# A change to a kernel

A Trainium2 kernel in raw Bass. Each change is traced through the code before it is run; then its result is given, and at the end why.

## The inputs

From the reference program:

~~~python
D_MODEL = 1024
BATCH = 1
SEQ = 256
DEPTH = 2
N_MEM = 256
HEAD_DIM = 64
ROPE_THETA = 500000.0
ROPE_FRACTION = 4
RMS_EPS = 1e-6
NEG_INF = -1e30
TINY = 1e-20
DSA_HEADS = 8
DSA_IDX_HEADS = 8
DSA_IDX_DIM = 32
DSA_TOPK = 256
DSA_QBLOCK = 128
MOBA_HEADS = 8
MOBA_BLOCK = 256
MOBA_TOPK = 3
MOBA_QBLOCK = 32
NSA_HEADS = 16
NSA_GROUPS = 4
NSA_CMP_LEN = 32
NSA_CMP_STRIDE = 16
NSA_SEL_LEN = 64
NSA_SEL_TOPK = 16
NSA_WINDOW = 512
NSA_QBLOCK = 32
NSA_FORCE = 1e4
MEM_HEADS = 4
MEM_HEAD_DIM = 128
D_FF = ((8 * D_MODEL + 3 * 256 - 1) // (3 * 256)) * 256
AB_SIZES = (DSA_HEADS * HEAD_DIM, HEAD_DIM, HEAD_DIM, DSA_IDX_HEADS * DSA_IDX_DIM, DSA_IDX_DIM, DSA_IDX_HEADS, MOBA_HEADS * HEAD_DIM, MOBA_HEADS * HEAD_DIM, MOBA_HEADS * HEAD_DIM)
AB_WIDTH = sum(AB_SIZES)
AB_MIX_WIDTH = (DSA_HEADS + MOBA_HEADS) * HEAD_DIM
C_SIZES = (NSA_HEADS * HEAD_DIM,) + (NSA_GROUPS * HEAD_DIM,) * 6 + (NSA_HEADS * 3,)
C_WIDTH = sum(C_SIZES)
C_MIX_WIDTH = NSA_HEADS * HEAD_DIM
def setup_inputs(seed=0):
    out = dict(first_inputs(seed))
    for name, value in second_inputs(seed + 1).items():
        if name != "x":
            out[name + "_2"] = value
    return out
def setup_inputs(seed=0):
    import zlib
    import numpy as np
    out = dict(_drawn_inputs(seed))
    spreads = {}
    factors = {'norm_mem': 8.0,
     'norm_mem_src': 7.384,
     'dsa_q_norm': 8.0,
     'dsa_k_norm': 8.0,
     'moba_q_norm': 8.0,
     'moba_k_norm': 8.0,
     'nsa_q_norm': 8.0,
     'nsa_kcmp_norm': 8.0,
     'nsa_ksel_norm': 8.0,
     'nsa_kwin_norm': 8.0,
     'nsa_cmp_pos_k': 7.731,
     'mem_q_norm': 8.0,
     'mem_k_norm': 8.0,
     'gm_ln_b_2': 20.39,
     'mla_q_norm_g_2': 8.0,
     'mla_kv_norm_g_2': 4.918,
     'hg_norm_g_2': 23.431,
     'ffn_norm_g_2': 3.654,
     'gm_ln_g_2': 8.0,
     'gm_b_s_2': 2.682,
     'ff_conv_b_2': 8.0}
    for name, (base, spread) in spreads.items():
        noise = np.random.default_rng([zlib.crc32(name.encode()), seed]).standard_normal(out[name].shape)
        drawn = base * np.exp(spread * noise) if base else spread * noise
        out[name] = jnp.asarray(drawn.astype(out[name].dtype))
    for name, factor in factors.items():
        out[name] = (out[name] * factor).astype(out[name].dtype)
    return out
~~~

## The kernel

This version passes the check below. Parts that the changes do not touch are left out, as marked.

~~~python
from contextlib import ExitStack
import numpy as np
import concourse.bass as bass
from concourse import mybir
F32 = mybir.dt.float32
I32 = mybir.dt.int32
ALU = mybir.AluOpType
ACT = mybir.ActivationFunctionType
AX_X = mybir.AxisListType.X
P = 128
TOK = 256
TT = TOK // P
D = 1024
DK = D // P
HD = 64
# ... lines 16 to 19 left out
AB_HEADS = 8
IDX_HEADS, IDX_DIM = 8, 32
NSA_HEADS, NSA_GROUPS = 16, 4
CMP_LEN, CMP_STRIDE = 32, 16
N_CMP = (TOK - CMP_LEN) // CMP_STRIDE + 1
# ... lines 25 to 37 left out
HALVES = (slice(0, P), slice(P, TOK))
# ... lines 39 to 68 left out
    for lin in plan:
        lin.tile0, lin.g0 = tile, group
        tile += lin.K * lin.N
        n = {"F": lin.N, "T": 2 * -(-lin.N // 4)}[lin.kind]
        lin.groups = n
# ... lines 74 to 81 left out
PLAN, FREER, TILES = make_plan()
# ... lines 83 to 88 left out
    at, out = 0, {}
# ... lines 90 to 99 left out
NORM_AB = (2 * AB_HEADS + AB_HEADS + 1) * HD
NORM_NSA = (NSA_HEADS + 2 * NSA_GROUPS) * HD
ROWS, NROWS = offsets([("ab", NORM_AB), ("nsa", NORM_NSA), ("kcmp", HD), ("memq0", MEM_DIM), ("memk0", MEM_DIM),
                       ("memq1", MEM_DIM), ("memk1", MEM_DIM), ("mla", MLA_QR + MLA_KVR)])
CONST, NCONST = offsets([("ident", P), ("ones", P), ("freq", 44), ("causal", TT * TOK), ("cmpmask", TT * 16),
# ... lines 105 to 112 stand in the diff
def build(nc, stream, adaw_d, crow_d, xin, memin, cols_d, rows_d, gmrows_d, gmws_d, cmpw_d, consts_d, pos_d, out_d):
    with ExitStack() as ctx:
# ... lines 115 to 121 left out
        rowt = sb("rowt", [P, NORM_AB])
# ... lines 123 to 130 left out
        stat = sb("stat", [P, 7, 56])
# ... lines 132 to 134 left out
        pair56 = ctx.enter_context(nc.psum_tensor("pair56", [P, 2, 512], F32))
        bank7 = ctx.enter_context(nc.psum_tensor("bank7", [P, 512], F32))
        banks = [pair01[:, 0, :], pair01[:, 1, :], *singles, pair56[:, 0, :], pair56[:, 1, :], bank7]
        spair = (pair56, pair01)
        SUMB, SB, TB = 4, (5, 6), (7, 3)
# ... lines 140 to 142 left out
        def sem(name):
            if name not in sems:
                sems[name] = ctx.enter_context(nc.semaphore(name))
            return sems[name]
        def view(at, *shape):
            n = int(np.prod(shape))
            v = arena[:, at:at + n]
            names = "abcde"[:len(shape)]
            if len(shape) > 1:
                v = v.rearrange(f"p ({' '.join(names)}) -> p {' '.join(names)}", **dict(zip(names[:-1], shape)))
            return v
        def col(name, i=0, n=1):
            at = COLS[name][0] + i
            return cols[:, at:at + n]
# ... lines 157 to 159 left out
        ident, ones = const("ident"), const("ones")
# ... lines 161 to 164 left out
        tm = view(TM, TT, 2688)
        qT, qrT, kT, kwT = view(QT, 8, TOK), view(QRT, 8, TOK), view(KT, 8, TOK), view(KWT, 4, TOK)
        oT = view(OT, 8, TOK)
        pb = view(PB, 3, 2, TOK)
        pT = view(PT, 2, 4, P)
        rtmp = view(QT, 4, TT, 44)
# ... lines 171 to 177 stand in the diff
        h1 = view(HID + 4224, 2, NSA_GROUPS, N_CMP)
        kcmp_tm = view(HID + 4352, 2, HD)
        kcmpT = view(HID + 4480, NSA_GROUPS * N_CMP)
        vcmp = view(HID + 4544, NSA_GROUPS, HD)
        blk = view(PB, 2, 2, CMP_LEN, N_CMP)
# ... lines 183 to 198 left out
        HGB = (5, 6, 7, 4)
        hg_lb = view(2048 * 8 + 3584, 8, DK)
        hg_o, hg_o2 = view(2048 * 2, TT, 1024), view(2048 * 3, TT, 1024)
        HG_OB, HG_TB = (3, 2, 5, 6), (7, 4)
# ... lines 203 to 264 left out
        def pair_jobs(c0, n, dst, d0):
            out = []
            for i in range(0, n, 2):
                m = min(2, n - i)
                out.append(dict(srcs=[tm[:, t, c0 + P * (i + j):c0 + P * (i + j + 1)] for j in range(m)
                                      for t in range(TT)], dst=dst[:, d0 + i:d0 + i + m, :]))
            return out
        turn_sets, n_turn = {}, [0]
        def add_turns(name, jobs):
            turn_sets[name] = (n_turn[0], jobs)
            n_turn[0] += len(jobs)
        dupk = view(HID + 1600, TT, 2 * HD)
        dupi = view(HID + 1856, TT, 4 * IDX_DIM)
        dupn = view(OT, TT, 8, 2 * HD)
        dupr = view(HID + 768, TT, 2 * HD)
# ... lines 280 to 294 stand in the diff
        add_turns("mla_a", pair_jobs(0, 2, view(HID, 3, TOK), 0) + [dict(srcs=[tm[:, t, 256:384] for t in range(TT)],
                                                                         dst=view(HID, 3, TOK)[:, 2:3, :])])
        add_turns("mla_kr", [dict(srcs=[dupr[:, t, :] for t in range(TT)], dst=krT.unsqueeze(1))])
        add_turns("mla_qr", pair_jobs(512, 4, qrT, 0))
# ... lines 299 to 329 left out
        def _(pool):
            def rows(n, name, at):
                o, w = ROWS[name]
                pool.dma_start(rowt[:, at:at + w], rows_d[:, o:o + w]).then_inc(sem("rows_in"), 16)
# ... lines 334 to 346 left out
            pool.wait_ge(sem("rows_in"), 16)
            pool.wait_ge(sem("rows_used0"), 1)
            rows(2, "memk0", rows(1, "memq0", 0))
            pool.wait_ge(sem("rows_in"), 48)
            pool.wait_ge(sem("rows_used1"), 1)
            rows(4, "kcmp", rows(3, "nsa", 0))
            pool.wait_ge(sem("rows_in"), 80)
            ada_tiles(0, ADA_T // 2 + ADA_RING)
            pool.wait_ge(sem("hid_free"), 1)
            pool.dma_start(view(HID, 2 * CMP_LEN * HD + 2 * HD), cmpw_d).then_inc(sem("cmpw_in"), 16)
            pool.wait_ge(sem("cmpw_in"), 16)
            pool.wait_ge(sem("rows_used2"), 1)
            rows(6, "memk1", rows(5, "memq1", 0))
            pool.wait_ge(sem("rows_in"), 112)
            pool.wait_ge(sem("rows_used3"), 1)
            rows(7, "mla", 0)
            pool.wait_ge(sem("rows_in"), 128)
# ... lines 364 to 372 left out
        def _(pe):
            seen, released = [0], [0]
            def mm(out, lhsT, rhs, start, stop):
                return nc.tensor.matmul(out, lhsT, rhs, start=start, stop=stop)
# ... lines 377 to 462 left out
            def h_ready(norm, kind="F"):
                base = H_DONE[norm]
                def ready(n, k, i):
                    if kind == "T":
                        n, i = 0, n
                        late = i == 0 and k == 2
                    else:
                        late = i == 0 and n == 1 and k == 2
                    if late and norm not in ("mem0", "mem1"):
                        norm_sum(norm, 1)
                    if n == 0 and i < TT:
                        pe.wait_ge(sem("h_done"), base + DK * i + k + 1)
                return ready
# ... lines 476 to 485 left out
            def turns(name, ready=None, value=1):
                first, jobs = turn_sets[name]
                if ready is not None:
                    pe.wait_ge(sem(ready), value)
                for j, job in enumerate(jobs, first):
                    if j >= 2:
                        pe.wait_ge(sem("turn_copied"), j - 1)
                    for b, src in enumerate(job["srcs"]):
                        last = nc.tensor.transpose(banks[TB[j % 2]][:, b * P:b * P + P], src, ident)
                    last.then_inc(sem("turned"), 1)
# ... lines 496 to 541 left out
            def ffn(i, norm):
                linear(f"up{i}", lambda k: h[:, k, :], h_ready(f"ffn{i}"), head=HEAD)
                linear(f"down{i}", lambda k: hid[:, k, :],
                       lambda n, k, i2: n == 0 and pe.wait_ge(sem("freed_dve"), FREER[PLAN[f"up{i}"].g0 + FT + k][1]),
                       norm=norm)
            def memory(i, norm):
# ... lines 548 to 552 left out
                pe.wait_ge(sem("turn_copied"), turn_sets[f"memq{i}"][0] + 2)
                lin = PLAN[f"memv{i}"]
                pe.wait_ge(sem("freed_dve"), FREER[lin.g0 + lin.groups - 1][1])
                attention(*(U_MEM0, U_MEM1)[i])
                pe.wait_ge(sem("o_read"), (U_MEM0, U_MEM1)[i][1])
                linear(f"memo{i}", lambda k: oT[:, k, :], norm=norm)
            def body():
# ... lines 560 to 616 stand in the diff
                linear("nsa_out", lambda k: oT[:, k, :], norm="mem1")
                memory(1, "ffn1")
                ffn(1, "mix2_0")
                for i in range(LAYERS2):
                    hin = (lambda k: h[:, k, :])
                    if i % 3 == 0:
# ... lines 623 to 625 left out
                        for f in range(GM_INNER // P):
# ... lines 627 to 629 left out
                            for c in range(TT):
                                last = mm(banks[SB[j % 2]][:, c * P:c * P + P], gm_v[:, c, f * P:f * P + P],
                                          gm_ws[:, f // 2, :], True, True)
                            last.then_inc(sem("gm_mix"), 1)
# ... lines 634 to 637 left out
                    elif i % 3 == 1:
# ... lines 639 to 641 left out
                        pe.wait_ge(sem("turn_copied"), turn_sets["mla_a"][0] + 2)
# ... lines 643 to 647 left out
                        pe.wait_ge(sem("turn_copied"), turn_sets["mla_qr"][0] + 2)
                        g = PLAN["mla_v"].g0 + PLAN["mla_v"].groups - 1
                        pe.wait_ge(sem("freed_dve"), FREER[g][1])
                        pe.wait_ge(sem("freed_act"), FREER[PLAN["mla_kn"].g0 + MLA_HEADS - 1][1])
# ... lines 652 to 654 left out
                    else:
                        linear("hg_f", hin, h_ready(f"mix2_{i}"), head=HEAD)
                        linear("hg_q", hin)
                        def level(lv):
                            pe.wait_ge(sem("hg_QK"), lv + 1)
                            n = hg_first[lv]
                            Q, K = (hg_Qs[lv % 2], hg_Ks[lv % 2]) if lv < 8 else (hg_q, hg_k)
# ... lines 662 to 741 left out
        def _(act):
            seq = [0]
            def link(ins):
                seq[0] += 1
                ins.then_inc(sem("act_chain"), 1)
                act.wait_ge(sem("act_chain"), seq[0])
# ... lines 748 to 766 left out
                    act.wait_ge(sem("freed_dve"), FREER[lin.g0 + k][1])
# ... lines 768 to 774 left out
                            act.wait_ge(sem("freed_dve"), FREER[lin.g0 + k][1])
# ... lines 776 to 782 left out
            def turn_copies(name):
                first, jobs = turn_sets[name]
                for j, job in enumerate(jobs, first):
                    act.wait_ge(sem("turned"), j + 1)
                    n = len(job["srcs"])
                    nc.scalar.copy(job["dst"], banks[TB[j % 2]][:, 0:n * P].rearrange("p (a t) -> p a t", t=TOK)
                                   ).then_inc(sem("turn_copied"), 1)
# ... lines 790 to 817 left out
            def roots(before, value, src, n, scale, after):
                act.wait_ge(sem(before), value)
                nc.scalar.activation(src, src, ACT.Sqrt, bias=EPS_COL[0:n], scale=scale).then_inc(sem(after), 1)
# ... lines 821 to 826 left out
            def conv(i):
# ... lines 828 to 839 left out
                def gate(t):
                    act.wait_ge(sem("freed_dve"), FREER[lin.g0 + t][1])
# ... lines 842 to 856 left out
            def body():
# ... lines 858 to 863 left out
                act.wait_ge(sem("angles_done"), 1)
# ... lines 865 to 895 stand in the diff
                squares("mem1")
# ... lines 897 to 899 left out
                for i in range(LAYERS2):
                    if i % 3 == 0:
                        lin = PLAN[f"gm_v{i}"]
                        for q in range(8):
                            act.wait_ge(sem("freed_dve"), FREER[lin.g0 + q][1])
# ... lines 905 to 972 left out
        def _(dve):
            seq = [0]
            def link(ins):
                seq[0] += 1
                ins.then_inc(sem("dve_chain"), 1)
                dve.wait_ge(sem("dve_chain"), seq[0])
# ... lines 979 to 1009 left out
                    add(n, slice(0, TOK)).then_inc(sem("freed_dve"), 1)
# ... lines 1011 to 1023 left out
                            add(n, HALVES[1]).then_inc(sem("freed_dve"), 1)
# ... lines 1025 to 1033 left out
                        V.tensor_copy(dst(n % 2, n // 2 * 512, w), banks[g % 2][:, 0:w]).then_inc(sem("freed_dve"), 1)
                    else:
                        V.tensor_copy(dst(n), banks[g % 2][:, 0:TOK]).then_inc(sem("freed_dve"), 1)
# ... lines 1037 to 1040 left out
                dve.wait_ge(sem("freed_dve"), FREER[lin.g0 + lin.groups - 1][1])
# ... lines 1042 to 1053 left out
            def rotate(src, heads, dim, rot, f0, tmp):
                half = rot // 2
                for t in range(TT):
                    v = src[:, t, :].rearrange("p (h d) -> p h d", d=dim)
                    a, b = v[:, :, 0:half], v[:, :, half:rot]
                    c = rope[:, 0, t, f0:f0 + half].unsqueeze(1).broadcast_to([P, heads, half])
                    s = rope[:, 1, t, f0:f0 + half].unsqueeze(1).broadcast_to([P, heads, half])
                    n = heads * half
                    w = [tmp[:, i * n:(i + 1) * n].rearrange("p (h d) -> p h d", d=half) for i in range(4)]
                    V.tensor_tensor(w[0], a, c, ALU.mult)
                    V.tensor_tensor(w[1], b, s, ALU.mult)
                    V.tensor_tensor(w[2], b, c, ALU.mult)
                    link(V.tensor_tensor(w[3], a, s, ALU.mult))
                    V.tensor_tensor(a, w[0], w[1], ALU.subtract)
                    link(V.tensor_tensor(b, w[2], w[3], ALU.add))
# ... lines 1069 to 1125 left out
                    ins.then_inc(sem("freed_dve"), 1)
# ... lines 1127 to 1137 left out
                                           y[:, 2:TOK], ALU.mult, ALU.add).then_inc(sem("freed_dve"), 1)
                    if t >= FT:
                        dve.wait_ge(sem("freed_dve"), FREER[g][1])
# ... lines 1141 to 1168 left out
            def memory(i):
# ... lines 1170 to 1176 left out
                    dve.wait_ge(sem("freed_dve"), FREER[lin.g0 + lin.groups - 1][1])
# ... lines 1178 to 1189 left out
                dve.wait_ge(sem("rows_in"), 16 * (3 if i == 0 else 7))
# ... lines 1191 to 1194 left out
                V.engine_nop().then_inc(sem("rows_used1" if i == 0 else "rows_used3"), 1)
# ... lines 1196 to 1198 left out
            def body():
                link(V.memset(stat[:, :, :], 0.0))
                V.memset(stat[:, 0, 0:1], EPS).then_inc(sem("eps_done"), 1)
# ... lines 1202 to 1215 left out
                for w, quarter in ((0, 0.25), (1, 0.0)):
                    dst = rtmp[:, w, :, :]
# ... lines 1218 to 1230 left out
                def mem_source(i):
                    for k in range(DK):
# ... lines 1233 to 1241 stand in the diff
                    V.reciprocal(rstd[:, 1, :], rstd[:, 0, :]).then_inc(sem("rstd_read"), 1)
                    dve.wait_ge(sem("rstd_read"), n)
                    for k in range(DK):
# ... lines 1245 to 1301 stand in the diff
                        return
                    for qt in range(TT):
                        ins = V.max(out=top8[:, qt, :], in_=score[:, qt, :])
# ... lines 1305 to 1313 left out
                residual("ab_out", "mem0", col("norm_mem0", 0, DK))
                memory(0)
                mem_source(1)
# ... lines 1317 to 1397 stand in the diff
                memory(1)
                V.engine_nop().then_inc(sem("gm_free"), 1)
# ... lines 1400 to 1406 left out
                for i in range(LAYERS2):
                    gate, gain = fin[:, 0, 0:DK], fin[:, 1, DK:2 * DK]
                    modulation(i, 1)
                    if i % 3 == 0:
# ... lines 1411 to 1425 left out
                        V.engine_nop().then_inc(sem("gm_var"), 1)
# ... lines 1427 to 1448 left out
                        dve.wait_ge(sem("freed_dve"), FREER[lin.g0 + lin.groups - 1][1])
# ... lines 1450 to 1462 left out
                        dve.wait_ge(sem("rows_in"), 16 * 8)
# ... lines 1464 to 1472 left out
                        dve.wait_ge(sem("freed_dve"), FREER[PLAN["mla_qr"].g0 + 1][1])
# ... lines 1474 to 1550 left out
                                          banks[(lin.g0 + g) % 2][:, :]).then_inc(sem("freed_dve"), 1)
# ... lines 1552 to 1620 left out
        lin = PLAN[name]
# ... lines 1622 to 1626 left out
        tiles = w.reshape(k, P, n, P).transpose(0, 2, 1, 3)
# ... lines 1628 to 1635 left out
def constants():
# ... lines 1637 to 1649 left out
    parts = {"ident": np.eye(P), "ones": np.ones((P, P)), "causal": causal, "cmpmask": cmpmask, "cmpvalid": valid,
# ... lines 1651 to 1653 left out
def kernel(**inputs):
    import concourse.bacc as _bacc
    from concourse.bass_utils import run_bass_kernel_spmd as _run
    a = {k: np.asarray(v) for k, v in inputs.items()}
    def cut(w, sizes):
# ... lines 1659 to 1666 stand in the diff
        parts[f"up{i}"], parts[f"down{i}"] = a["ffn_w_in"][i], a["ffn_w_out"][i]
    for i in range(LAYERS2):
        parts[f"cup{i}"], parts[f"cdown{i}"] = a["ff_w_up_2"][i], a["ff_w_down_2"][i]
# ... lines 1670 to 1679 left out
    both = lambda v: np.concatenate([v, v], axis=0)
# ... lines 1681 to 1687 left out
    for i in range(LAYERS2):
        cols[f"mix2_{i}"], cols[f"ffn2_{i}"] = column(a["mix_norm_g_2"][i]), column(a["ffn_norm_g_2"][i])
        cols[f"ada_b{i}"], cols[f"conv_b{i}"] = column(a["ada_b_2"][i]), column(a["ff_conv_b_2"][i])
# ... lines 1691 to 1697 stand in the diff
            "kcmp": a["nsa_kcmp_norm"][0], "memq0": a["mem_q_norm"][0], "memk0": a["mem_k_norm"][0],
            "memq1": a["mem_q_norm"][1], "memk1": a["mem_k_norm"][1],
            "mla": np.concatenate([a["mla_q_norm_g_2"][0], a["mla_kv_norm_g_2"][0]])}
    gmrows = np.stack([row(np.concatenate([a["gm_ln_g_2"][j], a["gm_ln_b_2"][j], a["gm_b_s_2"][j].reshape(-1)]))
# ... lines 1702 to 1705 left out
    pos = np.concatenate([a[n].reshape(TT, P).T for n in ("positions", "positions_2")], axis=1)
# ... lines 1707 to 1724 left out
~~~

## The check

Each version is built for the chip and then run in the instruction-level simulator with its race detector on. The run must end, and the outputs must be finite and agree with the reference within bounds. A version can fail by a data race, a semaphore race, a deadlock, NaN or inf, wrong values, a read of memory that it has not written, or a refusal by the build. The simulator fills memory that was never written with NaN and refuses most reads of bytes that still belong to an earlier tile.

## Change 1, to the kernel above

~~~diff
--- before.py
+++ after.py
@@ -105,8 +105,10 @@
                          ("cmpvalid", TT), ("levels", 8 * P), ("tri", P)])
 CONST_EARLY = CONST["causal"][0]
 GMROW = 2 * GM_INNER + GM_GROUPS * P
-AB_Q, AB_K, AB_BQ, AB_BK, AB_IQ, AB_IK, AB_AV, AB_BV, AB_IW = 0, 512, 576, 1088, 1600, 1856, 1888, 1952, 2464
-NS_Q, NS_KS, NS_KW, NS_KC, NS_VC, NS_VS, NS_VW, NS_G = 0, 1024, 1280, 1536, 1792, 2048, 2304, 2560
+AB_IQ, AB_IK, AB_IW, AB_AV, AB_K, AB_Q, AB_BQ, AB_BK, AB_BV = 0, 256, 288, 384, 448, 512, 1024, 1536, 2048
+NS_KC, NS_VC, NS_Q, NS_KS, NS_KW, NS_VS, NS_VW, NS_G = 0, 256, 512, 1536, 1792, 2048, 2304, 2560
+AB_PARTS = ((AB_K, 9), (AB_BQ, 8), (AB_BK, 8))
+NS_PARTS = ((NS_Q, 8), (NS_Q + 512, 8), (NS_KS, 8))
 HID, TM, QT = 0, 5632, 11008
 QRT, KT, KWT, OT, PB, PT, MEMS = QT + 2048, QT + 4096, QT + 6144, QT + 7168, QT + 9216, QT + 10752, QT + 11776
 ARENA = MEMS + 2 * DK * TOK
@@ -171,7 +173,7 @@
         memT, mT = view(MEMS, DK, TOK), view(MEMS + DK * TOK, DK, TOK)
         selmask = view(HID, TT, TOK)
         score = view(HID + 512, TT, TOK)
-        relu = view(HID + 1024, TT, TOK)
+        relu = view(HID + 2112, 3, 4, TOK)
         top8 = view(HID + 1536, TT, 8)
         w1k, w1v = view(HID, CMP_LEN, HD), view(HID + 2048, CMP_LEN, HD)
         w2 = view(HID + 4096, 2, HD)
@@ -280,15 +282,15 @@
         add_turns("idx", [dict(srcs=[tm[:, t, AB_IQ + P * j:AB_IQ + P * j + P] for j in range(2) for t in range(TT)],
                                dst=qrT[:, 0:2, :]),
                           dict(srcs=[dupi[:, t, :] for t in range(TT)], dst=qrT[:, 2:3, :])])
-        add_turns("ab", pair_jobs(AB_Q, 4, qT, 0) + pair_jobs(AB_BQ, 4, qT, 4)
-                  + [dict(srcs=[dupk[:, t, :] for t in range(TT)], dst=kT[:, 0:1, :])]
-                  + pair_jobs(AB_BK, 4, kT, 1))
+        add_turns("ab0", pair_jobs(AB_Q, 4, qT, 0) + [dict(srcs=[dupk[:, t, :] for t in range(TT)], dst=kT[:, 0:1, :])])
+        add_turns("ab1", pair_jobs(AB_BQ, 4, qT, 4))
+        add_turns("ab2", pair_jobs(AB_BK, 4, kT, 1))
         for i in range(2):
             add_turns(f"memk{i}", pair_jobs(0, 4, kT, 0))
             add_turns(f"memq{i}", pair_jobs(1024, 4, qT, 0))
             if i == 0:
+                add_turns("nsa_c", pair_jobs(NS_KC, 4, qrT, 0))
                 add_turns("nsa_q", pair_jobs(NS_Q, 8, qT, 0))
-                add_turns("nsa_c", pair_jobs(NS_KC, 4, qrT, 0))
                 add_turns("nsa_k", [dict(srcs=[dupn[:, t, g + j, :] for j in range(2) for t in range(TT)],
                                          dst=(kT if g < 4 else kwT)[:, g % 4:g % 4 + 2, :]) for g in range(0, 8, 2)])
                 add_turns("nsa_qr", pair_jobs(NS_Q, 8, qrT, 0))
@@ -560,57 +562,78 @@
                 pe.wait_ge(sem("const_in"), 16)
                 for k in range(DK):
                     norm_part("mix0", k)
-                def memory_norm(group):
+                def idx_batch(b):
+                    if b >= 1:
+                        pe.wait_ge(sem("idx_relu"), 2 * b)
+                    for i in range(2):
+                        for a in range(2):
+                            r = 32 * (2 * (b % 2) + a)
+                            last = mm(banks[SB[a]][:, i * TOK:i * TOK + TOK], qrT[r:r + 32, i, b // 2 * P:b // 2 * P + P],
+                                      qrT[r:r + 32, 2, :], True, True)
+                            if i == 1:
+                                last.then_inc(sem("idx_scores"), 1)
+                def ab_between(group):
                     if group == 1:
                         for k in range(DK):
                             norm_part("mem", k)
-                linear("ab_in", lambda k: h[:, k, :], first_ready, memory_norm)
-                turns("idx", "idx_rope")
-                pe.wait_ge(sem("turn_copied"), turn_sets["idx"][0] + 2)
-                for qt in range(TT):
-                    for hd in range(IDX_HEADS):
-                        j = qt * IDX_HEADS + hd
-                        b = 32 * (hd % 4)
-                        if j >= 2:
-                            pe.wait_ge(sem("idx_read"), j - 1)
-                        mm(banks[SB[j % 2]][:, 0:TOK], qrT[b:b + 32, hd // 4, qt * P:qt * P + P],
-                           qrT[b:b + 32, 2, :], True, True).then_inc(sem("idx_scores"), 1)
-                turns("ab", "ab_rope")
-                pe.wait_ge(sem("turn_copied"), turn_sets["ab"][0] + len(turn_sets["ab"][1]))
-                pe.wait_ge(sem("idx_read"), TT * IDX_HEADS)
+                    if group == 2:
+                        turns("idx", "idx_rope")
+                    if group == 3:
+                        pe.wait_ge(sem("turn_copied"), turn_sets["idx"][0] + 2)
+                    if 3 <= group < 7:
+                        idx_batch(group - 3)
+                    if group in (5, 7, 9):
+                        turns(f"ab{group // 2 - 2}", "ab_rope", group // 2 - 1)
+                linear("ab_in", lambda k: h[:, k, :], first_ready, ab_between)
+                pe.wait_ge(sem("turn_copied"), turn_sets["ab2"][0] + len(turn_sets["ab2"][1]))
+                pe.wait_ge(sem("idx_relu"), 8)
+                lin = PLAN["ab_in"]
+                pe.wait_ge(sem("freed_dve"), FREER[lin.g0 + lin.groups - 1][1])
                 attention(*U_MOBA)
                 attention(*U_DSA)
                 pe.wait_ge(sem("o_read"), U_DSA[1])
                 linear("ab_out", lambda k: oT[:, k, :], norm="mem0")
                 memory(0, "ffn0")
                 ffn(0, "mix1")
-                linear("nsa_in", lambda k: h[:, k, :], h_ready("mix1", "T"))
-                turns("nsa_q", "nsa_normed")
-                turns("nsa_c")
-                turns("nsa_k", "nsa_rope")
-                pe.wait_ge(sem("cmpw_in"), 16)
-                pe.wait_ge(sem("blk_done"), 2)
-                for kv, w1 in enumerate((w1k, w1v)):
-                    for l in range(CMP_LEN):
-                        for e in range(2):
-                            last = mm(banks[e][0:HD, kv * 64:kv * 64 + 2 * N_CMP],
-                                      w1[HD * e:HD * e + HD, l, :], blk[HD * e:HD * e + HD, kv, :, l, :],
-                                      l == 0, l == CMP_LEN - 1)
-                last.then_inc(sem("cmp1_done"), 1)
-                pe.wait_ge(sem("cmp_silu"), 1)
-                mm(banks[1][0:NSA_GROUPS * N_CMP, 128:128 + HD], h1[0:HD, 0, :, :].rearrange("p g n -> p (g n)"),
-                   w2[0:HD, 0, :], True, True)
-                for g in range(NSA_GROUPS):
-                    last = mm(banks[1][0:N_CMP, 192 + g * HD:192 + (g + 1) * HD], h1[0:HD, 1, g, :], w2[0:HD, 1, :],
-                              True, True)
-                last.then_inc(sem("cmp2_done"), 1)
-                pe.wait_ge(sem("kcmp_normed"), 1)
-                mm(banks[0][:, 256:256 + NSA_GROUPS * N_CMP],
-                   kcmp_tm[0:NSA_GROUPS * N_CMP, :, :].rearrange("p a d -> p (a d)"),
-                   ident[0:NSA_GROUPS * N_CMP, 0:NSA_GROUPS * N_CMP], True, True).then_inc(sem("kcmp_turned"), 1)
+                def compress():
+                    pe.wait_ge(sem("cmpw_in"), 16)
+                    pe.wait_ge(sem("blk_done"), 2)
+                    for kv, w1 in enumerate((w1k, w1v)):
+                        for l in range(CMP_LEN):
+                            for e in range(2):
+                                last = mm(banks[SB[e]][0:HD, kv * 64:kv * 64 + 2 * N_CMP],
+                                          w1[HD * e:HD * e + HD, l, :], blk[HD * e:HD * e + HD, kv, :, l, :],
+                                          l == 0, l == CMP_LEN - 1)
+                    last.then_inc(sem("cmp1_done"), 1)
+                def compress_out():
+                    pe.wait_ge(sem("cmp_silu"), 1)
+                    mm(banks[SB[1]][0:NSA_GROUPS * N_CMP, 128:128 + HD],
+                       h1[0:HD, 0, :, :].rearrange("p g n -> p (g n)"), w2[0:HD, 0, :], True, True)
+                    for g in range(NSA_GROUPS):
+                        last = mm(banks[SB[1]][0:N_CMP, 192 + g * HD:192 + (g + 1) * HD], h1[0:HD, 1, g, :],
+                                  w2[0:HD, 1, :], True, True)
+                    last.then_inc(sem("cmp2_done"), 1)
+                def nsa_between(group):
+                    if group == 2:
+                        turns("nsa_c", "freed_dve", FREER[PLAN["nsa_in"].g0 + 1][1])
+                    if group == 4:
+                        compress()
+                    if group == 5:
+                        compress_out()
+                    if group == 7:
+                        pe.wait_ge(sem("kcmp_normed"), 1)
+                        mm(banks[SB[0]][:, 256:256 + NSA_GROUPS * N_CMP],
+                           kcmp_tm[0:NSA_GROUPS * N_CMP, :, :].rearrange("p a d -> p (a d)"),
+                           ident[0:NSA_GROUPS * N_CMP, 0:NSA_GROUPS * N_CMP], True, True).then_inc(sem("kcmp_turned"), 1)
+                        turns("nsa_q", "nsa_normed", 2)
+                    if group == 9:
+                        turns("nsa_k", "nsa_rope")
+                linear("nsa_in", lambda k: h[:, k, :], h_ready("mix1", "T"), nsa_between)
                 turns("nsa_qr", "nsa_q_rope")
                 pe.wait_ge(sem("turn_copied"), turn_sets["nsa_qr"][0] + len(turn_sets["nsa_qr"][1]))
                 pe.wait_ge(sem("kcmp_done"), 1)
+                lin = PLAN["nsa_in"]
+                pe.wait_ge(sem("freed_dve"), FREER[lin.g0 + lin.groups - 1][1])
                 for kind in range(3):
                     attention(*U_NSA[kind])
                 pe.wait_ge(sem("o_read"), U_NSA[2][1])
@@ -865,31 +888,53 @@
                 nc.scalar.activation(rope[:, :, :, :].rearrange("p a t f -> p (a t f)"),
                                      rtmp[:, 0:2, :, :].rearrange("p a t f -> p (a t f)"),
                                      ACT.Sin).then_inc(sem("rope_done"), 1)
-                roots("ab_sums", 1, stat[:, 1, 0:TT * 25], P, 1.0 / HD, "ab_root")
+                def idx_relu(b):
+                    for a in range(2):
+                        act.wait_ge(sem("idx_scores"), 2 * b + a + 1)
+                        if b >= 3:
+                            act.wait_ge(sem("idx_read"), b - 2)
+                        nc.scalar.activation(relu[:, b % 3, 2 * a:2 * a + 2, :],
+                                             banks[SB[a]][:, :].rearrange("p (a t) -> p a t", a=2), ACT.Relu
+                                             ).then_inc(sem("idx_relu"), 1)
+                def ab_roots(i):
+                    roots("ab_sums", i + 1, stat[:, 1, 0:TT * AB_PARTS[i][1]], P, 1.0 / HD, "ab_root")
                 turn_copies("idx")
-                turn_copies("ab")
+                idx_relu(0)
+                ab_roots(0)
+                idx_relu(1)
+                idx_relu(2)
+                turn_copies("ab0")
+                ab_roots(1)
+                idx_relu(3)
+                turn_copies("ab1")
+                ab_roots(2)
+                turn_copies("ab2")
                 attention(*U_MOBA)
                 attention(*U_DSA)
                 squares("mem0")
                 memory(0, "ffn0")
                 gates("up0", 0)
                 squares("mix1")
-                roots("nsa_sums", 1, stat[:, 1, 0:TT * 24], P, 1.0 / HD, "nsa_root")
-                act.wait_ge(sem("nsa_gate_in"), 1)
-                nc.scalar.activation(stat[:, 5:7, 0:48], tm[:, :, NS_G:NS_G + 48], ACT.Sigmoid
-                                     ).then_inc(sem("nsa_gates"), 1)
-                turn_copies("nsa_q")
+                def nsa_roots(i):
+                    roots("nsa_sums", i + 1, stat[:, 1, 0:TT * NS_PARTS[i][1]], P, 1.0 / HD, "nsa_root")
                 turn_copies("nsa_c")
-                turn_copies("nsa_k")
+                nsa_roots(0)
                 act.wait_ge(sem("cmp1_done"), 1)
                 for kv in range(2):
                     for e in range(2):
                         ins = nc.scalar.activation(
                             h1[0:HD, kv, e:4:2, :],
-                            banks[e][0:HD, kv * 64:kv * 64 + 2 * N_CMP].rearrange(
+                            banks[SB[e]][0:HD, kv * 64:kv * 64 + 2 * N_CMP].rearrange(
                                 "p (a n) -> p a n", a=2), ACT.Silu)
                 ins.then_inc(sem("cmp_silu"), 1)
+                nsa_roots(1)
                 roots("kcmp_sums", 1, stat[0:NSA_GROUPS * N_CMP, 2, 0:1], NSA_GROUPS * N_CMP, 1.0 / HD, "kcmp_root")
+                turn_copies("nsa_q")
+                nsa_roots(2)
+                turn_copies("nsa_k")
+                act.wait_ge(sem("nsa_gate_in"), 1)
+                nc.scalar.activation(stat[:, 5:7, 0:48], tm[:, :, NS_G:NS_G + 48], ACT.Sigmoid
+                                     ).then_inc(sem("nsa_gates"), 1)
                 turn_copies("nsa_qr")
                 for kind in range(3):
                     attention(*U_NSA[kind])
@@ -1233,9 +1278,7 @@
                         ins = V.tensor_scalar(mT[:, k, :], memT[:, k, :], col(f"norm_mem_src{i}", k), None, ALU.mult)
                     ins.then_inc(sem("mT_done"), 1)
                 normalise("mix0", col("norm_mix0", 0, DK), 0)
-                def memory_norm(group):
-                    if group != 1:
-                        return
+                def memory_norm():
                     n = ROOTS["mem"] + 1
                     dve.wait_ge(sem("mem_in"), 16)
                     dve.wait_ge(sem("root_done"), n)
@@ -1245,57 +1288,75 @@
                         ins = V.tensor_tensor(memT[:, k, :], memT[:, k, :], rstd[:, 1, :], ALU.mult)
                     link(ins)
                     mem_source(0)
-                def queries_keys(group):
-                    if group != 2 * (AB_AV // 512) + 1:
-                        return
-                    dve.wait_ge(sem("freed_dve"), FREER[PLAN["ab_in"].g0 + group][1])
+                def heads_normed(part, c0, heads, row, sums_sig, root_sig, value, scratch):
+                    sums = stat[:, 1, 0:TT * heads]
+                    src = tm[:, :, c0:c0 + heads * HD]
+                    sq = view(scratch, TT, heads * HD)
+                    link(V.tensor_tensor(sq, src, src, ALU.mult))
+                    V.tensor_reduce(sums, sq.rearrange("p t (h d) -> p (t h) d", d=HD), AX_X, ALU.add
+                                    ).then_inc(sem(sums_sig), 1)
+                    dve.wait_ge(sem(root_sig), value)
+                    link(V.reciprocal(sums, sums))
+                    for t in range(TT):
+                        v = src[:, t].rearrange("p (h d) -> p h d", d=HD)
+                        link(V.tensor_tensor(v, v, sums[:, t * heads:(t + 1) * heads].unsqueeze(2)
+                                             .broadcast_to([P, heads, HD]), ALU.mult))
+                        ins = V.tensor_tensor(src[:, t], src[:, t], rowt[:, row:row + heads * HD], ALU.mult)
+                    return ins
+                def queries_keys(i):
+                    c0, heads = AB_PARTS[i]
+                    link(heads_normed(i, c0, heads, c0 - AB_K, "ab_sums", "ab_root", i + 1, OT))
+                    rotate(tm[:, :, c0:c0 + heads * HD], heads, HD, 16, 0, view(OT + 1152, 512))
+                    if i == 0:
+                        for t in range(TT):
+                            ins = V.tensor_copy(dupk[:, t, :].rearrange("p (a d) -> p a d", a=2),
+                                                tm[:, t, AB_K:AB_K + HD].unsqueeze(1).broadcast_to([P, 2, HD]))
+                    else:
+                        ins = V.engine_nop()
+                    ins.then_inc(sem("ab_rope"), 1)
+                def index_rope():
                     dve.wait_ge(sem("rope_done"), 1)
-                    tmp = view(KT, 1024)
-                    rotate(tm[:, :, AB_IQ:AB_IQ + 288], IDX_HEADS + 1, IDX_DIM, IDX_DIM // 4, 8, tmp)
+                    rotate(tm[:, :, AB_IQ:AB_IQ + 288], IDX_HEADS + 1, IDX_DIM, IDX_DIM // 4, 8, view(KT, 1024))
                     for t in range(TT):
                         ins = V.tensor_copy(dupi[:, t, :].rearrange("p (a d) -> p a d", a=4),
                                             tm[:, t, AB_IK:AB_IK + IDX_DIM].unsqueeze(1).broadcast_to([P, 4, IDX_DIM]))
                     ins.then_inc(sem("idx_rope"), 1)
-                    sums = stat[:, 1:3, :].rearrange("p a b -> p (a b)")[:, 0:TT * 25]
-                    sq = view(QT, TT, NORM_AB)
-                    src = tm[:, :, 0:NORM_AB]
-                    link(V.tensor_tensor(sq, src, src, ALU.mult))
-                    V.tensor_reduce(sums, sq.rearrange("p t (h d) -> p (t h) d", d=HD), AX_X, ALU.add
-                                    ).then_inc(sem("ab_sums"), 1)
-                    dve.wait_ge(sem("rows_in"), 16)
-                    dve.wait_ge(sem("ab_root"), 1)
-                    link(V.reciprocal(sums, sums))
-                    for t in range(TT):
-                        v = src[:, t].rearrange("p (h d) -> p h d", d=HD)
-                        link(V.tensor_tensor(v, v, sums[:, t * 25:(t + 1) * 25].unsqueeze(2).broadcast_to([P, 25, HD]),
-                                             ALU.mult))
-                        ins = V.tensor_tensor(src[:, t], src[:, t], rowt[:, 0:NORM_AB], ALU.mult)
-                        link(ins)
-                    V.engine_nop().then_inc(sem("rows_used0"), 1)
-                    rotate(src, 25, HD, 16, 0, view(KT, 1024))
-                    for t in range(TT):
-                        ins = V.tensor_copy(dupk[:, t, :].rearrange("p (a d) -> p a d", a=2),
-                                            tm[:, t, AB_K:AB_K + HD].unsqueeze(1).broadcast_to([P, 2, HD]))
-                    ins.then_inc(sem("ab_rope"), 1)
+                def index_scores(b):
+                    qt = b // 2
+                    for a in range(2):
+                        dve.wait_ge(sem("idx_relu"), 2 * b + a + 1)
+                        for i in range(2):
+                            hd = 4 * i + 2 * (b % 2) + a
+                            w = tm[:, qt, AB_IW + hd:AB_IW + hd + 1]
+                            r = relu[:, b % 3, 2 * a + i, :]
+                            if hd == 0:
+                                ins = V.tensor_scalar(score[:, qt, :], r, w, None, ALU.mult)
+                            else:
+                                ins = V.scalar_tensor_tensor(score[:, qt, :], r, w, score[:, qt, :], ALU.mult, ALU.add)
+                            link(ins)
+                    V.engine_nop().then_inc(sem("idx_read"), 1)
                 def panels(group):
-                    memory_norm(group)
-                    queries_keys(group)
+                    lin = PLAN["ab_in"]
+                    dve.wait_ge(sem("freed_dve"), FREER[lin.g0 + group][1])
+                    if group == 1:
+                        index_rope()
+                    if group == 2:
+                        memory_norm()
+                    if group == 3:
+                        dve.wait_ge(sem("rows_in"), 16)
+                        queries_keys(0)
+                    if group == 5:
+                        queries_keys(1)
+                        index_scores(0)
+                        index_scores(1)
+                    if group == 7:
+                        queries_keys(2)
+                        V.engine_nop().then_inc(sem("rows_used0"), 1)
+                        index_scores(2)
+                        index_scores(3)
                 evacuate("ab_in", lambda t, c, w: tm[:, t, c:c + w], panels)
-                lin = PLAN["ab_in"]
-                dve.wait_ge(sem("freed_dve"), FREER[lin.g0 + lin.groups - 1][1])
                 dve.wait_ge(sem("const_late"), 16)
                 for qt in range(TT):
-                    for hd in range(IDX_HEADS):
-                        j = qt * IDX_HEADS + hd
-                        dve.wait_ge(sem("idx_scores"), j + 1)
-                        w = tm[:, qt, AB_IW + hd:AB_IW + hd + 1]
-                        s = banks[SB[j % 2]][:, 0:TOK]
-                        dst = score[:, qt, :] if hd == 0 else relu[:, j % 2, :]
-                        ins = V.tensor_scalar(dst, s, 0.0, w, ALU.max, ALU.mult)
-                        ins.then_inc(sem("idx_read"), 1)
-                        dve.wait_ge(sem("idx_read"), j + 1)
-                        if hd:
-                            link(V.tensor_tensor(score[:, qt, :], score[:, qt, :], dst, ALU.add))
                     link(V.tensor_tensor(score[:, qt, :], score[:, qt, :], causal[:, qt, :], ALU.add))
                 def top_round(i):
                     if i >= TOPK // 8:
@@ -1317,81 +1378,73 @@
                 up_tiles(0)
                 residual("down0", "mix1", col("norm_mix1", 0, DK), None, ada_tiles((3, 2, 2, 2, 2, 2)))
                 V.engine_nop().then_inc(sem("hid_free"), 1)
-                def normed_heads(group):
-                    if group != 2 * ((NORM_NSA - 1) // 512) + 1:
-                        return
-                    dve.wait_ge(sem("freed_dve"), FREER[PLAN["nsa_in"].g0 + group][1])
-                    sums = stat[:, 1, 0:TT * 24]
-                    src = tm[:, :, 0:NORM_NSA]
-                    sq = view(QT, TT, NORM_NSA)
-                    link(V.tensor_tensor(sq, src, src, ALU.mult))
-                    V.tensor_reduce(sums, sq.rearrange("p t (h d) -> p (t h) d", d=HD), AX_X, ALU.add
-                                    ).then_inc(sem("nsa_sums"), 1)
-                    dve.wait_ge(sem("rows_in"), 16 * 5)
-                    dve.wait_ge(sem("nsa_root"), 1)
-                    link(V.reciprocal(sums, sums))
-                    for t in range(TT):
-                        v = src[:, t].rearrange("p (h d) -> p h d", d=HD)
-                        link(V.tensor_tensor(v, v, sums[:, t * 24:(t + 1) * 24].unsqueeze(2).broadcast_to([P, 24, HD]),
-                                             ALU.mult))
-                        ins = V.tensor_tensor(src[:, t], src[:, t], rowt[:, 0:NORM_NSA], ALU.mult)
-                        if t == 0:
-                            link(ins)
-                    ins.then_inc(sem("nsa_normed"), 1)
-                def rotated_keys(group):
-                    if group != 2 * ((NORM_NSA - 1) // 512) + 3:
-                        return
-                    dve.wait_ge(sem("nsa_normed"), 1)
+                def query_parts(i):
+                    c0, heads = NS_PARTS[i]
+                    return heads_normed(i, c0, heads, c0 - NS_Q, "nsa_sums", "nsa_root", i + 1, KT)
+                def rotated_keys():
                     rotate(tm[:, :, NS_KS:NS_KS + 512], 8, HD, 16, 0, view(HID + 4800, 512))
                     for t in range(TT):
                         ins = V.tensor_copy(dupn[:, t].rearrange("p h (a d) -> p h a d", a=2),
                                             tm[:, t, NS_KS:NS_KS + 512].rearrange("p (h d) -> p h d", d=HD)
                                             .unsqueeze(2).broadcast_to([P, 8, 2, HD]))
                     ins.then_inc(sem("nsa_rope"), 1)
+                def windows():
+                    first, jobs = turn_sets["nsa_c"]
+                    dve.wait_ge(sem("turn_copied"), first + len(jobs))
+                    for kv in range(2):
+                        for pr in range(2):
+                            steps = qrT[:, 2 * kv + pr, :].rearrange("p (m r) -> p r m", r=CMP_STRIDE)
+                            for a in range(CMP_LEN // CMP_STRIDE):
+                                pos = col("pos_k" if kv == 0 else "pos_v", a * CMP_STRIDE, CMP_STRIDE)
+                                ins = V.tensor_tensor(blk[:, kv, pr, a * CMP_STRIDE:(a + 1) * CMP_STRIDE, :],
+                                                      steps[:, :, a:a + N_CMP],
+                                                      pos.unsqueeze(2).broadcast_to([P, CMP_STRIDE, N_CMP]), ALU.add)
+                        ins.then_inc(sem("blk_done"), 1)
+                rows = NSA_GROUPS * N_CMP
+                def compressed():
+                    dve.wait_ge(sem("cmp2_done"), 1)
+                    kc = kcmp_tm[0:rows, 0, :]
+                    link(V.tensor_copy(kc, banks[SB[1]][0:rows, 128:128 + HD]))
+                    V.tensor_copy(vcmp[0:N_CMP, :, :],
+                                  banks[SB[1]][0:N_CMP, 192:448].rearrange("p (g d) -> p g d", g=4))
+                    link(V.tensor_tensor(kcmp_tm[0:rows, 1, :], kc, kc, ALU.mult))
+                    V.tensor_reduce(stat[0:rows, 2, 0:1], kcmp_tm[0:rows, 1, :], AX_X, ALU.add
+                                    ).then_inc(sem("kcmp_sums"), 1)
+                    dve.wait_ge(sem("kcmp_root"), 1)
+                    link(V.reciprocal(stat[0:rows, 2, 1:2], stat[0:rows, 2, 0:1]))
+                    gain = rowt[0:rows, NORM_NSA:NORM_NSA + HD]
+                    link(V.scalar_tensor_tensor(kcmp_tm[0:rows, 1, :], kc, stat[0:rows, 2, 1:2], gain,
+                                                ALU.mult, ALU.mult))
+                    V.tensor_copy(kcmp_tm[0:rows, 0, :], kcmp_tm[0:rows, 1, :]).then_inc(sem("kcmp_normed"), 1)
                 def panels(group):
-                    normed_heads(group)
-                    rotated_keys(group)
+                    dve.wait_ge(sem("freed_dve"), FREER[PLAN["nsa_in"].g0 + group][1])
+                    if group == 3:
+                        windows()
+                        dve.wait_ge(sem("rows_in"), 16 * 5)
+                        query_parts(0).then_inc(sem("nsa_normed"), 1)
+                    if group == 5:
+                        query_parts(1).then_inc(sem("nsa_normed"), 1)
+                    if group == 6:
+                        compressed()
+                    if group == 7:
+                        link(query_parts(2))
+                        V.engine_nop().then_inc(sem("rows_used2"), 1)
+                        rotated_keys()
+                    if group == 8:
+                        dve.wait_ge(sem("kcmp_turned"), 1)
+                        V.tensor_copy(kcmpT, banks[SB[0]][:, 256:256 + rows]).then_inc(sem("kcmp_done"), 1)
+                        first, jobs = turn_sets["nsa_q"]
+                        dve.wait_ge(sem("turn_copied"), first + len(jobs))
+                        rotate(tm[:, :, NS_Q:NS_Q + 1024], NSA_HEADS, HD, 16, 0, view(HID + 4800, 512))
+                        V.engine_nop().then_inc(sem("nsa_q_rope"), 1)
                 evacuate("nsa_in", lambda t, c, w: tm[:, t, c:c + w], panels)
                 lin = PLAN["nsa_in"]
                 dve.wait_ge(sem("freed_dve"), FREER[lin.g0 + lin.groups - 1][1])
                 V.engine_nop().then_inc(sem("nsa_gate_in"), 1)
-                first, jobs = turn_sets["nsa_c"]
-                dve.wait_ge(sem("turn_copied"), first + len(jobs))
-                for kv in range(2):
-                    for pr in range(2):
-                        steps = qrT[:, 2 * kv + pr, :].rearrange("p (m r) -> p r m", r=CMP_STRIDE)
-                        for a in range(CMP_LEN // CMP_STRIDE):
-                            pos = col("pos_k" if kv == 0 else "pos_v", a * CMP_STRIDE, CMP_STRIDE)
-                            ins = V.tensor_tensor(blk[:, kv, pr, a * CMP_STRIDE:(a + 1) * CMP_STRIDE, :],
-                                                  steps[:, :, a:a + N_CMP],
-                                                  pos.unsqueeze(2).broadcast_to([P, CMP_STRIDE, N_CMP]), ALU.add)
-                    ins.then_inc(sem("blk_done"), 1)
-                first, jobs = turn_sets["nsa_k"]
-                dve.wait_ge(sem("turn_copied"), first + len(jobs))
-                first, jobs = turn_sets["nsa_q"]
-                dve.wait_ge(sem("turn_copied"), first + len(jobs))
-                rotate(tm[:, :, NS_Q:NS_Q + 1024], NSA_HEADS, HD, 16, 0, view(HID + 4800, 512))
-                dve.wait_ge(sem("cmp2_done"), 1)
-                rows = NSA_GROUPS * N_CMP
-                kc = kcmp_tm[0:rows, 0, :]
-                link(V.tensor_copy(kc, banks[1][0:rows, 128:128 + HD]))
-                V.tensor_copy(vcmp[0:N_CMP, :, :], banks[1][0:N_CMP, 192:448].rearrange("p (g d) -> p g d", g=4))
-                link(V.tensor_tensor(kcmp_tm[0:rows, 1, :], kc, kc, ALU.mult))
-                V.tensor_reduce(stat[0:rows, 2, 0:1], kcmp_tm[0:rows, 1, :], AX_X, ALU.add).then_inc(sem("kcmp_sums"), 1)
-                dve.wait_ge(sem("kcmp_root"), 1)
-                link(V.reciprocal(stat[0:rows, 2, 1:2], stat[0:rows, 2, 0:1]))
-                gain = rowt[0:rows, NORM_NSA:NORM_NSA + HD]
-                link(V.scalar_tensor_tensor(kcmp_tm[0:rows, 1, :], kc, stat[0:rows, 2, 1:2], gain, ALU.mult, ALU.mult))
-                V.tensor_copy(kcmp_tm[0:rows, 0, :], kcmp_tm[0:rows, 1, :]).then_inc(sem("kcmp_normed"), 1)
-                dve.wait_ge(sem("kcmp_normed"), 1)
-                V.engine_nop().then_inc(sem("rows_used2"), 1)
                 dve.wait_ge(sem("nsa_gates"), 1)
                 gv = stat[:, 5:7, 0:48].rearrange("p t (h c) -> p t h c", c=3)
                 for t in range(TT):
                     link(V.tensor_scalar(gv[:, t, :, 0], gv[:, t, :, 0], const("cmpvalid")[:, t:t + 1], None, ALU.mult))
-                dve.wait_ge(sem("kcmp_turned"), 1)
-                V.tensor_copy(kcmpT, banks[0][:, 256:256 + rows]).then_inc(sem("kcmp_done"), 1)
-                V.engine_nop().then_inc(sem("nsa_q_rope"), 1)
                 for kind in range(3):
                     attention(*U_NSA[kind])
                 residual("nsa_out", "mem1", col("norm_mem1", 0, DK))
@@ -1659,8 +1712,8 @@
         return np.split(w, np.cumsum(sizes)[:-1], axis=1)
     aq, ak, av, iq, ik, iw, bq, bk, bv = cut(a["ab_w_in"][0], [512, 64, 64, 256, 32, 8, 512, 512, 512])
     q, kc, vc, ks, vs, kw, vw, gt = cut(a["nsa_w_in"][0], [1024] + [256] * 6 + [48])
-    parts = {"ab_in": np.concatenate([aq, ak, bq, bk, iq, ik, av, bv, iw], 1), "ab_out": a["ab_w_out"][0],
-             "nsa_in": np.concatenate([q, ks, kw, kc, vc, vs, vw, gt], 1), "nsa_out": a["nsa_w_out"][0]}
+    parts = {"ab_in": np.concatenate([iq, ik, iw, np.zeros((D, 88), np.float32), av, ak, aq, bq, bk, bv], 1), "ab_out": a["ab_w_out"][0],
+             "nsa_in": np.concatenate([kc, vc, q, ks, kw, vs, vw, gt], 1), "nsa_out": a["nsa_w_out"][0]}
     for i in range(2):
         parts[f"memk{i}"], parts[f"memv{i}"] = np.split(a["mem_w_kv"][i], 2, axis=1)
         parts[f"memq{i}"], parts[f"memo{i}"] = a["mem_w_q"][i], a["mem_w_o"][i]
@@ -1691,7 +1744,7 @@
         cols[f"conv_w{i}"] = np.concatenate([column(a["ff_conv_w_2"][i, j]) for j in range(3)], 1)
     row = lambda v: np.broadcast_to(v, (P, v.size))
     rep = lambda v, n: np.tile(v, n)
-    rows = {"ab": np.concatenate([rep(a["dsa_q_norm"][0], 8), a["dsa_k_norm"][0], rep(a["moba_q_norm"][0], 8),
+    rows = {"ab": np.concatenate([a["dsa_k_norm"][0], rep(a["dsa_q_norm"][0], 8), rep(a["moba_q_norm"][0], 8),
                                   rep(a["moba_k_norm"][0], 8)]),
             "nsa": np.concatenate([rep(a["nsa_q_norm"][0], 16), rep(a["nsa_ksel_norm"][0], 4),
                                    rep(a["nsa_kwin_norm"][0], 4)]),
~~~

### Trace

1. Hunks in order.
- Offsets: AB becomes IQ 0, IK 256, IW 288, AV 384, K 448, Q 512, BQ 1024, BK 1536, BV 2048. NSA puts KC, VC first and Q at 512. AB_PARTS and NS_PARTS are new.
- `relu` moves to HID+2112, shape 3×4×256.
- Turn sets: `ab` splits into ab0, ab1, ab2; `nsa_c` goes before `nsa_q`.
- PE: index scores, turns and compression move into callbacks of the linears; compression moves from banks 0/1 to SB 5/6; three `freed_dve` waits are added.
- ACT: Relu of scores, three roots per layer, new copy order.
- DVE: norms by part (scratch OT, KT), `index_scores`, `windows`, `compressed`, and `panels` by group.
- Host: weight columns (88 zeros) and the `ab` row order.

2. Do layouts and weights agree? AB: 256+32+8+88=384, av to 448, ak to 512, aq to 1024, bq to 1536, bk to 2048, bv to 2560. That is 20 tiles, as 2472 rounded up was, so 10 groups; tm has 2688 columns. The padding code at 1622 is left out. NSA: kc, vc to 512, q to 1536, ks, kw to 2048, vs, vw to 2560, gt to 2608. Gains: `c0 - AB_K` gives 0, 576, 1088, ending at 1600, against k, 8 q, 8 bq, 8 bk. NSA gives 0, 512, 1024, ending at 1536, where the kcmp gain starts. Both agree.

3. Are columns complete when a panel reads them? The evacuation writes `dst(n % 2, n // 2 * 512, w)`, so group 1 ends 0..511, 3 ends 1023, 5 ends 1535, 7 ends 2047. `index_rope` reads 0..287 at group 1. Part 0 reads 448..1023 at 3, part 1 1024..1535 at 5, part 2 at 7. NSA is alike. Each panel first waits on `FREER[lin.g0 + group][1]`, which covers the same-engine read after write.

4. Does scratch overlap live data? relu spans HID+2112 to 5184, below TM at 5632; dupi ends exactly at 2112, dupk at 1856, score at 1024, top8 at 1552. OT scratch takes 2×576=1152 words and rotate's 4×72=288 from OT+1152, inside 2048. KT scratch in NSA is 1024 words; kT is overwritten only by nsa_k copies, which follow `nsa_rope`, after `query_parts(2)`. The NSA rotation uses 4×128=512 at HID+4800, after vcmp ends at 4800.

5. Index batches by hand. b=0: r=0 and 32, both blocks i into bank 5 (a=0) and 6 (a=1); heads 4i+a. b=1: r=64, 96. b=3: qt=1, r=64, 96. Within one bank both matmuls of a batch use the same row tile; the next batch, with other rows, waits `idx_relu` ≥ 2b, so no row-tile collision. The second start flag clears bank bits only, not data (the Trainium skill's PSUM page), and nothing accumulates afterwards. ACT writes `relu[:, b % 3, 2a:2a+2]`, DVE reads `2 * a + i` with hd = 4i+2(b%2)+a, the same head. hd==0 comes first for b=0 and b=2, so score is initialised. Slot 0 is rewritten at b=3 after `idx_read` ≥ 1, which follows a linked last read.

6. Can the AB phase deadlock? Banks 0/1 alternate, so PE group g+3 needs DVE's copy g+1, after panels(g). Thus panels(g) may need PE only up to callback g+2.
- panels(1) needs `rope_done`; even if ACT does the mem root first, that needs only callback 1.
- Callback 2 transposes idx after `idx_rope`; callback 3 needs its copies and issues batch 0.
- ACT: relu(0), then ab_roots(0), fed by panels(3). Callback 4 issues batch 1 after relu(0). Callback 5 needs `idx_relu` 4, which needs ab_sums 1: group 3 is already issued and its panel needs no later PE work.
- Batch 2 precedes ab0's turns, matching relu(2) before turn_copies("ab0").
- panels(5) needs ab_root 2, behind ab0's copies, issued in callback 5. Its scores need `idx_relu` 4. relu(3) needs batch 3 (callback 6) and `idx_read` 1, from panels(5), which does not need relu(3).
- panels(7) needs ab_root 3, behind ab1's copies, callback 7 with `ab_rope` 2. Callback 9 waits for 3, given in panels(7).
Acyclic, whether a callback stands before or after its group.

7. Turn numbering: idx 0,1; ab0 2,3,4; ab1 5,6; ab2 7,8; later nsa_c, nsa_q, nsa_k, nsa_qr. PE and ACT take them in that order. Does job 4 stall on `turn_copied` 3? ACT copies job 2 then without needing job 4.

8. Can the NSA phase deadlock? Callback 2 turns nsa_c once group 1 is freed; panels(3) waits for those copies, writes blk, then needs nsa_root 1, next on ACT. Callback 4 waits `blk_done` 2 and cmpw, whose `hid_free` precedes nsa_in. ACT does silu, nsa_roots(1), kcmp root. Callback 5 needs `cmp_silu`; panels(5) needs root 2, behind silu, from callback 4. panels(6) needs callback 5. Callback 7 needs `kcmp_normed` from panels(6) and `nsa_normed` 2 from panels(5). panels(7) needs root 3 behind nsa_q copies, callback 7. panels(8) needs `kcmp_turned` and the nsa_q copies, both callback 7. Callback 9 needs `nsa_rope` from panels(7). The gate activation sits after nsa_k copies, before nsa_qr; `nsa_gate_in` needs just the last evacuation. No cycle.

9. PSUM in compression: each e has its own bank, so the two 64-row tiles never share one; kv=1's start clears bits after kv=0's sum has finished. compress_out writes bank 6 after silu's reads. DVE's reads of bank 6 precede `kcmp_normed`; the turned matmul writes bank 5. Attention later waits `kcmp_done`, the last read. In AB, attention waits `idx_relu` 8 and the last freed group, closing banks 5, 6, 0 and 1.

10. Overwrites of inputs: could rotating Q destroy the unrotated nsa_q source? `dve.wait_ge(sem("turn_copied"), first + len(jobs))` precedes it. Does nsa_qr overwrite qrT before windows reads it? It follows `nsa_q_rope`, in DVE order later. rowt: rows_used0 follows part 2's linked multiply; rows_used2 follows the linked kcmp gain read and `link(query_parts(2))`. dupn in OT is read by turns before attention produces oT.

11. Links in `heads_normed`: square linked, reduce signalled to ACT, reciprocal linked, scaling linked before the gain multiply. The returned multiply is linked in AB and for part 2; for NSA parts 0 and 1 it has a semaphore for PE, and linked instructions stand before the later rotation. sums has 18 or 16 entries of 56, and ACT's roots use the same count. Operands are legal: the Relu reads 512 fp32 of one bank; the scalar is a [P,1] SBUF operand; GpSimd touches no PSUM.

12. Nothing found fails. The riskiest new access is the reuse of relu slot 0 at batch 3, closed by `act.wait_ge(sem("idx_read"), b - 2)`; next is moving compression inside the linear, closed by its SB banks and `cmp_silu`. The remaining doubt is in left-out lines: the callback in `linear`, the weight padding, and hidden users of OT or HID. The forecast is a pass.

Verdict before the run: it passes the check (chance of passing: 83 in 100).

### Result

The version passed the check. It also gave the right result on a Trainium2 chip.

## Why change 1 passed

A near version failed with a data race:

~~~text
PsumBankConflict: PSUM bank conflict (core 0): PE WRITE(pair56) and the earlier PE WRITE(pair56) both use PSUM bank 5, partitions 0-31, and nothing orders them: the earlier instruction is PE instruction #55 and engine PE is only synchronized with PE instructions through #46. PSUM collision: two Tensor Engine matmuls from different row tiles (stationary operands at SBUF partitions 0 and 32, tiling mode 32x128) write the same PSUM bank quadrant (partitions 0-127 and 0-127) without ordering. The PE array runs different row tiles of one tiling mode concurrently; on trn2 this is NRT error 1004 (PSUM_COLLISION) at 4 or more fp32 columns per matmul and silently wrong sums at 1-2 columns.
[cut]
~~~

From that version to this one (the hunks that bear on the fault; 2 others are left out):

~~~diff
--- before.py
+++ after.py
@@ -566,10 +566,11 @@
                     if b >= 1:
                         pe.wait_ge(sem("idx_relu"), 2 * b)
-                    for hd in range(4 * (b % 2), 4 * (b % 2) + 4):
-                        r = 32 * (hd % 4)
-                        last = mm(banks[SB[hd // 2 % 2]][:, hd % 2 * TOK:hd % 2 * TOK + TOK],
-                                  qrT[r:r + 32, hd // 4, b // 2 * P:b // 2 * P + P], qrT[r:r + 32, 2, :], True, True)
-                        if hd % 2:
-                            last.then_inc(sem("idx_scores"), 1)
+                    for i in range(2):
+                        for a in range(2):
+                            r = 32 * (2 * (b % 2) + a)
+                            last = mm(banks[SB[a]][:, i * TOK:i * TOK + TOK], qrT[r:r + 32, i, b // 2 * P:b // 2 * P + P],
+                                      qrT[r:r + 32, 2, :], True, True)
+                            if i == 1:
+                                last.then_inc(sem("idx_scores"), 1)
                 def ab_between(group):
                     if group == 1:
@@ -1319,13 +1324,15 @@
                 def index_scores(b):
                     qt = b // 2
-                    for hd in range(4 * (b % 2), 4 * (b % 2) + 4):
-                        dve.wait_ge(sem("idx_relu"), 2 * b + hd % 4 // 2 + 1)
-                        w = tm[:, qt, AB_IW + hd:AB_IW + hd + 1]
-                        r = relu[:, b % 3, hd % 4, :]
-                        if hd == 0:
-                            ins = V.tensor_scalar(score[:, qt, :], r, w, None, ALU.mult)
-                        else:
-                            ins = V.scalar_tensor_tensor(score[:, qt, :], r, w, score[:, qt, :], ALU.mult, ALU.add)
-                        link(ins)
+                    for a in range(2):
+                        dve.wait_ge(sem("idx_relu"), 2 * b + a + 1)
+                        for i in range(2):
+                            hd = 4 * i + 2 * (b % 2) + a
+                            w = tm[:, qt, AB_IW + hd:AB_IW + hd + 1]
+                            r = relu[:, b % 3, 2 * a + i, :]
+                            if hd == 0:
+                                ins = V.tensor_scalar(score[:, qt, :], r, w, None, ALU.mult)
+                            else:
+                                ins = V.scalar_tensor_tensor(score[:, qt, :], r, w, score[:, qt, :], ALU.mult, ALU.add)
+                            link(ins)
                     V.engine_nop().then_inc(sem("idx_read"), 1)
                 def panels(group):
~~~

The change could most easily have broken in the indexer scores, where 32-row matmuls from different row tiles go into banks 5 and 6.

This version uses `r = 32 * (2 * (b % 2) + a)` with `banks[SB[a]]`. In each batch, bank 5 therefore receives one row tile (start 0 or 64) and bank 6 another (32 or 96), for i=0 and i=1 alike. The next batch changes rows but first waits `pe.wait_ge(sem("idx_relu"), 2 * b)`, so ACT has already read both earlier outputs. DVE follows the new head order with `hd = 4 * i + 2 * (b % 2) + a` and reads the matching slot `2 * a + i`.

The near version used `banks[SB[hd // 2 % 2]]` with `r = 32 * (hd % 4)`. Heads 0 and 1, at rows 0 and 32, both went to bank 5 with no wait between them. The message names bank 5 and stationary partitions 0 and 32, and it calls PE #55 the earlier of the two writes, so #55 is likely head 0's matmul and the refused write head 1's.

The rule, given by the message and by the Trainium skill's PSUM page, is that different row tiles may not write one bank at the same time. Disjoint columns do not help, since the collision is by bank and quadrant.

The trace in hindsight. The forecast was right. Step 5 decided it: it ran the batches and found that "Within one bank both matmuls of a batch use the same row tile", with `idx_relu` ordering the next batch. Step 9 made the same check for compression. Recounted: relu ends at HID+5184, dupi at 2112, AB has 20 tiles and 10 groups, and the AB turn jobs are 0 to 8. Steps 6 and 8 rested on the unseen callback code inside `linear`, though step 6 allowed for either placement, and step 2 on the unseen padding code. The simulator pass and the correct chip result settle those doubts for this input.

To carry over. When small-K matmuls are batched into shared PSUM banks, list the start partition of the stationary operand, the tiling mode and the bank for every matmul with no drain or wait that covers the earlier matmuls between them, and check that no bank quadrant receives two row tiles of one tiling mode, even at disjoint columns.
